# A change to a kernel

A Trainium2 kernel in raw Bass. Each change is traced through the code before it is run; then its result is given, and at the end why.

## The inputs

From the reference program:

~~~python
D_MODEL = 1024
BATCH = 1
SEQ = 1024
DEPTH = 2
N_MEM = 256
D_MAIN = D_MODEL
N_POOL_GROUPS = 4
POOL_WINDOWS = (2, 4, 8, 16)
POOL_GROUP = D_MAIN // N_POOL_GROUPS
FOX_HEADS = 16
FOX_HEAD_DIM = D_MAIN // FOX_HEADS
MEM_HEADS = 4
MEM_HEAD_DIM = 128
D_MEM = MEM_HEADS * MEM_HEAD_DIM
D_MIX = D_MAIN + D_MEM
D_IN = 2 * D_MIX
N_A = DEPTH // 2
N_B = DEPTH - N_A
Q_BLOCK = 128
ALPHA = (2 * DEPTH) ** 0.25
BETA = (8 * DEPTH) ** -0.25
LN_EPS = 1e-5
DEPTH_2 = 1
MIX_WIDTH = D_MODEL
GMLP_WIDTH = MIX_WIDTH // 2
RWKV_WIDTH = MIX_WIDTH - GMLP_WIDTH
HEAD_DIM = 64
GMLP_HEADS = GMLP_WIDTH // HEAD_DIM
RWKV_HEADS = RWKV_WIDTH // HEAD_DIM
CHUNK = 128
DECAY_LORA = 32
ICLR_LORA = 32
GATE_LORA = 96
RWKV_PROJ = 3 * RWKV_WIDTH + DECAY_LORA + ICLR_LORA + GATE_LORA
IN_WIDTH = 2 * GMLP_WIDTH + RWKV_PROJ
N_GROUPS = 4
EXPERTS_PER_GROUP = 8
N_EXPERTS = N_GROUPS * EXPERTS_PER_GROUP
TOP_K = 2
EXPERT_HIDDEN = 512
MOE_BLOCK = 128
RMS_EPS = 1e-6
GN_EPS = 64e-5
def setup_inputs(seed=0):
    out = dict(first_inputs(seed))
    for name, value in second_inputs(seed + 1).items():
        if name != "x":
            out[name + "_2"] = value
    return out
def setup_inputs(seed=0):
    import zlib
    import numpy as np
    out = dict(_drawn_inputs(seed))
    spreads = {}
    factors = {'mem': 2.888,
     'w_mem_kv': 2.747,
     'pool_scale': 3.359,
     'ada_b_2': 4.137,
     'norm1_g_2': 3.245,
     'gmlp_ln_w_2': 8.0,
     'gmlp_ln_b_2': 8.0,
     'gmlp_bs_2': 3.234,
     'rwkv_w2_2': 8.0,
     'rwkv_k_k_2': 21.809,
     'rwkv_k_a_2': 4.827,
     'rwkv_gn_w_2': 8.0,
     'rwkv_gn_b_2': 39.903,
     'norm2_g_2': 3.248,
     'router_group_b_2': 8.0,
     'router_expert_b_2': 25.15}
    for name, (base, spread) in spreads.items():
        noise = np.random.default_rng([zlib.crc32(name.encode()), seed]).standard_normal(out[name].shape)
        drawn = base * np.exp(spread * noise) if base else spread * noise
        out[name] = __import__('jax').numpy.asarray(drawn.astype(out[name].dtype))
    for name, factor in factors.items():
        out[name] = (out[name] * factor).astype(out[name].dtype)
    return out
~~~

## The kernel

This version passes the check below. Parts that the changes do not touch are left out, as marked.

~~~python
import math
from contextlib import ExitStack
import concourse.bass as bass
from concourse import mybir
F32 = mybir.dt.float32
F32R = mybir.dt.float32r
BF16 = mybir.dt.bfloat16
I32 = mybir.dt.int32
U32 = mybir.dt.uint32
ALU = mybir.AluOpType
ACT = mybir.ActivationFunctionType
X = mybir.AxisListType.X
P = 128
D = 1024
S = 1024
NT = S // P
ND = D // P
# ... lines 18 to 24 left out
N_MEM = 256
NM = N_MEM // P
# ... lines 27 to 37 left out
        self.banks, self.full, self.free = banks, full, free
        self.n, self.at = 0, {}
    def take(self, key):
        self.at[key] = self.n
        self.n += 1
        before = self.n - len(self.banks)
        return self.banks[self.at[key] % len(self.banks)], (before if before > 0 else None)
    def next(self):
        before = self.n + 1 - len(self.banks)
        return self.banks[self.n % len(self.banks)], (before if before > 0 else None)
    def nth(self, key):
        return self.at[key] + 1
# ... lines 50 to 53 left out
        self.sem, self.n = sem, 0
# ... lines 55 to 60 left out
        self.nc, self.ctx = nc, ctx
        self.of_stage = None
    def sem(self, name):
        if self.of_stage is None:
            return self.ctx.enter_context(self.nc.semaphore(name))
        self.of_stage.append(self.nc.alloc_semaphore(name=name))
        return self.of_stage[-1]
# ... lines 68 to 73 left out
    def sb(self, name, shape, dt=F32, ctx=None, **options):
        return (ctx or self.ctx).enter_context(self.nc.sbuf_tensor(name, shape, dt, **options))
# ... lines 76 to 79 left out
    bank, free = ring.next()
# ... lines 81 to 83 left out
class SplitX:
    def __init__(self, nc, E, name):
        self.nc, self.E = nc, E
        self.hi_set = E.sem(name + "_x_hi_set")
# ... lines 88 to 90 left out
    def rest(self, dve):
        E = self.E
        for d in range(ND):
            dve.wait_ge(self.hi_set, d + 1)
            self.nc.vector.tensor_tensor(E.x_lo[:, d, :], E.xT[:, d, :], E.x_hi[:, d, :].bitcast(F32), ALU.subtract)
class SplitProducts:
    def __init__(self, nc, E, name, st, used):
        self.nc, self.E, self.used = nc, E, used
        self.slots = [E.sb(f"{name}_{i}", [P, ND, P], ctx=st) for i in range(2)]
        self.landed = [E.sem(f"{name}_landed{i}") for i in range(2)]
        self.hi, self.lo = ([E.sb(f"{name}_{x}{i}", [P, ND, P], F32R, ctx=st) for i in range(2)] for x in ("hi", "lo"))
        self.hi_set, self.split = E.sem(name + "_hi_set"), E.sem(name + "_split")
        self.ahead = len(E.w0_hi)
    def load(self, sp, n, src):
        if n >= self.ahead + 2:
            sp.wait_ge(self.split, n - self.ahead - 1)
        sp.dma_start(self.slots[n % 2][:], src).then_inc(self.landed[n % 2], 16)
    def split_weights(self, pool, end):
        for n in range(self.ahead, end):
# ... lines 110 to 112 left out
            pool.wait_ge(self.landed[b], 16 * ((n - self.ahead) // 2 + 1))
            self.nc.gpsimd.tensor_copy(self.hi[b][:], self.slots[b][:]).then_inc(self.hi_set, 1)
            pool.wait_ge(self.hi_set, n - self.ahead + 1)
            self.nc.gpsimd.tensor_tensor(self.lo[b][:], self.slots[b][:], self.hi[b][:].bitcast(F32), ALU.subtract).then_inc(self.split, 1)
    def project(self, pe, bank, n, hf):
        E, cols = self.E, slice(hf * HALF, (hf + 1) * HALF)
# ... lines 119 to 128 left out
def stage_constants(nc, E, A):
    with ExitStack() as st:
        mem_rows = E.sb("mem_rows", [P, NM, D], ctx=st)
# ... lines 132 to 138 stand in the diff
        small_landed = E.sem("small_landed")
        const_set = E.sem("const_set")
        groups = [("mem", m, h) for m in range(NM) for h in range(2)]
        groups += [("x", t, h) for t in range(NT) for h in range(2)]
# ... lines 143 to 149 stand in the diff
                sp.dma_start(E.pool_scale[:], A["pool_scale_cols"]).then_inc(small_landed, 16)
# ... lines 151 to 156 left out
            def _(pool):
                nc.gpsimd.memset(E.ident[:], 0.0).then_inc(id_set, 1)
                nc.gpsimd.memset(E.causal[:], 0.0).then_inc(id_set, 1)
                pool.wait_ge(id_set, 2)
                nc.gpsimd.affine_select(out=E.ident[:], in_=E.ident[:], compare_op=ALU.not_equal, fill=1.0, base=0,
                                        pattern=[[-1, P]], channel_multiplier=1).then_inc(id_set, 1)
                nc.gpsimd.affine_select(out=E.causal[:], in_=E.causal[:], compare_op=ALU.is_ge, fill=MASKED, base=0,
                                        pattern=[[-1, P]], channel_multiplier=1).then_inc(id_set, 1)
                for g, w in enumerate(POOL_WINDOWS):
                    nc.gpsimd.iota(E.icount[:, g, :], pattern=[[1, PAD]], base=1, channel_multiplier=0,
                                   allow_small_or_imprecise_dtypes=True).then_inc(const_set, 1)
            @block.tensor
# ... lines 169 to 176 stand in the diff
                        pe.wait_ge(x_landed2, 16)
# ... lines 178 to 180 left out
                    rows = mem_rows if what == "mem" else x_rows
# ... lines 182 to 209 left out
def stage_memory_kv(nc, E, A):
    with ExitStack() as st:
        halves, landed = E.kv_w, E.kv_landed
        ring = Ring(E.banks, E.sem("mkv_full"), E.sem("mkv_free"))
        split = SplitX(nc, E, "kv")
        with nc.Block() as block:
# ... lines 216 to 247 left out
            def _(pool):
                hi_set = E.sem("w0_first_hi_set")
# ... lines 250 to 259 left out
        self.nc, self.E, self.ringA, self.ringD = nc, E, ringA, ringD
# ... lines 261 to 352 left out
        ringA = Ring(E.banks[0:4], E.sem("l0A_full"), E.sem("l0A_free"))
        ringD = Ring(E.banks[4:8], E.sem("l0D_full"), E.sem("l0D_free"))
# ... lines 355 to 488 left out
        self.nc, self.E, self.ring, self.rows_set, self.to, self.scale, self.shift = nc, E, ring, rows_set, to, scale, shift
        self.rows = [E.sb(f"{name}_rows{i}", [P, D], ctx=st) for i in range(2)]
# ... lines 491 to 526 left out
def stage_out(nc, E, A, layer, rows_in, rows_out, modulate=False, whole=NY):
# ... lines 528 to 552 left out
        ringD = Ring(E.banks[0:4], E.sem("outD_full" + n), E.sem("outD_free" + n))
        ringA = Ring(E.banks[4:8], E.sem("outA_full" + n), E.sem("outA_free" + n))
# ... lines 555 to 702 left out
class Forget:
    def __init__(self, nc, E, A, ring, room, st):
        self.nc, self.E, self.A, self.ring = nc, E, A, ring
# ... lines 706 to 709 left out
        self.landed, self.stored = E.sem("wf_landed"), E.sem("cum_stored")
# ... lines 711 to 724 left out
        nc, E = self.nc, self.E
# ... lines 726 to 734 left out
    def softplus(self, act):
        nc, e, of = self.nc, self.e, self.set
# ... lines 737 to 742 left out
    def biased(self, dve, link):
        V, ring, of = self.nc.vector, self.ring, self.set
# ... lines 745 to 751 left out
    def sums(self, dve, link):
        V, of = self.nc.vector, self.set
# ... lines 754 to 757 left out
def stage_fox(nc, E, A):
# ... lines 759 to 761 left out
    with ExitStack() as st:
        land = E.sb("w1_land", [P, ND, P], ctx=st)
        w_hi, w_lo = E.w1_hi, E.w1_lo
# ... lines 765 to 775 left out
        ident, causal = (E.sb(f"fox_{x}", [P, P], BF16, ctx=st) for x in ("ident", "causal"))
# ... lines 777 to 794 left out
        of_slot = {}
# ... lines 796 to 818 left out
        def values_of(n):
# ... lines 820 to 826 stand in the diff
                def project(k, d0, d1):
# ... lines 828 to 905 left out
            def _(sp):
                def load_w(m):
                    wait(sp, w_split, m - FIRST)
                    sp.dma_start(land[:], columns(*loads[m])).then_inc(w_landed, 16)
                def load_ncum(hd):
                    if hd >= 2:
                        sp.wait_ge(score_free, 2 * (NT * (hd // 2) - 1) + hd % 2 + 1)
# ... lines 913 to 920 stand in the diff
                        for j in range(2):
                            load_ncum(2 * loads[m][1] + j)
                wo_rows = A["w_out"][1].rearrange("(c p) n -> p c n", p=P)
# ... lines 924 to 932 stand in the diff
                nc.gpsimd.tensor_copy(causal[:], E.causal[:]).then_inc(mask_set, 1)
                for m in range(FIRST, len(loads)):
# ... lines 935 to 937 left out
                    nc.gpsimd.tensor_copy(w_hi[b][:], land[:]).then_inc(w_hi_set, 1)
                    pool.wait_ge(w_hi_set, m - FIRST + 1)
                    nc.gpsimd.tensor_tensor(w_lo[b][:], land[:], w_hi[b][:].bitcast(F32), ALU.subtract).then_inc(w_split, 1)
# ... lines 941 to 1055 left out
def stage_memory_and_gates(nc, E, A, layer):
    n = f"{layer}"
    with ExitStack() as st:
        NW = 4
        with ExitStack() as raw:
            w = E.w1 + [E.sb(f"wm_{i}", [P, ND, P], ctx=raw) for i in range(2, NW)]
        w_lo = E.w1_lo + [E.sb(f"wm_lo{i}", [P, ND, P], F32R, ctx=st) for i in range(2, NW)]
        w_hi = E.w1_hi
        landed = E.w1_landed + [E.sem(f"wm_landed{i}") for i in range(2, NW)]
        w_hi_set, w_split = E.sem("wm_hi_set"), E.sem("wm_split")
        qT = [E.sb(f"mem_qT{i}", [P, S], ctx=st) for i in range(2)]
        ringA = Ring(E.banks[0:4], E.sem("mA_full"), E.sem("mA_free"))
        ringD = Ring(E.banks[4:8], E.sem("mD_full"), E.sem("mD_free"))
        attn = MemoryAttention(nc, E, layer, ringA, ringD, st)
        mod = Modulation(nc, E, A, ringD, st)
# ... lines 1071 to 1250 left out
HD = 64
NPAIR = RW // P
C = 64
# ... lines 1254 to 1266 left out
        self.nc, self.E, self.A, self.ring = nc, E, A, ring
        self.w = [E.sb(f"ada_{i}", [P, self.HD_, HALF], ctx=st) for i in range(2)]
        self.landed = [E.sem(f"ada_landed{i}") for i in range(2)]
# ... lines 1270 to 1273 left out
        self.rows = [E.sb(f"gate_rows{i}", [P, HALF], ctx=st) for i in range(2)]
# ... lines 1275 to 1278 left out
        A, gain = self.A, self.gain
        for to, src in ((self.c_cols[:], A["c_2_cols"]), (self.b[:], A["ada_b_2_cols"]),
                        (gain[:, 0:ND], A["norm1_g_2_cols"]), (gain[:, ND:2 * ND], A["norm2_g_2_cols"])):
# ... lines 1282 to 1302 left out
        V, to = self.nc.vector, self.sum[g % self.SUMS][:]
# ... lines 1304 to 1321 left out
        nc, E, part = self.nc, self.E, self.sum[g % self.SUMS]
        bank, free = self.ring.take(("ada", g))
# ... lines 1324 to 1331 left out
    def take(self, dve, link, g):
        V, E, ring = self.nc.vector, self.E, self.ring
        dve.wait_ge(ring.full, ring.nth(("ada", g)))
        bank = ring.bank(("ada", g))
        if g in self.GATES:
            i, hf = self.GATES.index(g) // 2, g % 2
            dve.wait_ge(self.b_landed[hf], 16 * (i + 1))
            link(dve, V.tensor_tensor(self.rows[hf][:], bank[:], self.rows[hf][:], ALU.add))
            dve.sem_inc(ring.free, 1)
            dve.sem_inc(self.rows_set, 1)
        else:
            V.tensor_tensor(E.mod[:, 4 * g:4 * g + 4], bank[:, 0:4], self.b[:, 4 * g:4 * g + 4], ALU.add).then_inc(ring.free, 1)
    def gains(self, dve, link):
        V, E, ring = self.nc.vector, self.E, self.ring
# ... lines 1346 to 1349 left out
def stage_rwkv_pairs(nc, E, A):
    with ExitStack() as st:
        NW = 3
# ... lines 1353 to 1373 left out
        full = E.sb("m_full", [P, P], ctx=st)
# ... lines 1375 to 1379 left out
        W = NT * C
        abT, akT, rbT, rkT, Xm, XT, T1 = (E.sb(x, [P, 2, W], ctx=st) for x in ("abT", "akT", "rbT", "rkT", "Xm", "XT", "LX"))
        L = E.sb("L", [P, LEVELS, 2, W], ctx=st)
        aAV, GH = (E.sb(x, [P, 2, NT, 2 * HD], ctx=st) for x in ("aAV", "GH"))
# ... lines 1384 to 1386 left out
        ringA = Ring(E.banks[0:4], E.sem("rwA_full"), E.sem("rwA_free"))
        ringD = Ring(E.banks[4:8], E.sem("rwD_full"), E.sem("rwD_free"))
# ... lines 1389 to 1394 stand in the diff
        win = w_in[:, :, 2 * GW:]
        KIND = "rkv"
        fill = {("small", 0): 1, ("first", 0): 3}
        for c in range(NPAIR):
            fill |= {("X", c): 1, ("ak", c): 1, ("GH", c): 1, ("N", c): 1}
# ... lines 1400 to 1423 left out
        chunks = [(t, slice(q * C, (q + 1) * C)) for t in range(NT) for q in range(2)]
        of = lambda t: slice(t * C, (t + 1) * C)
        other = lambda rows: slice(C - rows.start, P - rows.start)
        with nc.Block() as block:
            @block.tensor
            def _(pe):
                def take(ring, key):
                    bank, free = ring.take(key)
# ... lines 1432 to 1437 stand in the diff
                            bank = take(ringA, ("lora", i, hf))
# ... lines 1439 to 1534 left out
                def tail(c):
# ... lines 1536 to 1546 left out
                    pe.wait_ge(ringA.free, ringA.nth(("GH", c, 1, 1)))
                    heads = [slice(j * HD, (j + 1) * HD) for j in range(2)]
                    halves = [slice(q * C, (q + 1) * C) for q in range(2)]
                    of_tiles = [(q, rows, j, o) for q, rows in enumerate(halves) for j, o in enumerate(heads)]
# ... lines 1551 to 1557 left out
                    for t in range(NT):
                        for q, rows, j, o in of_tiles:
                            nc.tensor.matmul(banks[q][o, of(t)], tok["b"][rows, t, o], GH[rows, j, t, HD:2 * HD], start=True, stop=False)
                        for q, rows, j, o in of_tiles:
                            last = nc.tensor.matmul(banks[q][o, of(t)], tok["k"][rows, t, o], tok["v"][rows, t, o], start=False, stop=True)
# ... lines 1563 to 1574 stand in the diff
                            for j in range(2):
                                cols = slice((t % UNITS) * P + j * HD, (t % UNITS) * P + (j + 1) * HD)
                                for rows in halves:
                                    nc.tensor.matmul(bank[rows, cols], rbT[rows, j, of(t)], GH[rows, j, t, HD:2 * HD], start=True, stop=False)
# ... lines 1579 to 1584 stand in the diff
                for name, *args in script:
# ... lines 1586 to 1588 left out
            def _(sp):
# ... lines 1590 to 1618 left out
                        load(m)
# ... lines 1620 to 1625 stand in the diff
                def tail(c):
                    fill_("GH", c)
                    fill_("N", c)
                    sp.wait_ge(ringD.free, ringD.nth(("Q", c, 1)))
                    sp.wait_ge(ringA.free, ringA.nth(("Yi", c, 1)))
# ... lines 1631 to 1636 stand in the diff
                load_uv(0)
# ... lines 1638 to 1656 left out
                for name, *args in script:
                    if name in steps:
                        steps[name](*args)
                    if name == "fill" and args[0] == "level" and args[1] == NPAIR - 1:
# ... lines 1661 to 1666 stand in the diff
            @block.gpsimd
# ... lines 1668 to 1720 left out
            def _(act):
                def got(key):
# ... lines 1723 to 1728 stand in the diff
                            if i > 0 and hf == 0:
# ... lines 1730 to 1939 left out
                        V.tensor_tensor(chunk(QTs, q), u3(ringD.bank(("Q", c, q))), chunk(r[c % 2][:], q), ALU.add).then_inc(ringD.free, 1)
# ... lines 1941 to 1951 left out
EXPERTS = N_GROUPS * PER_GROUP
TOP_K = 2
EH = 512
ASSIGNED = S * TOP_K
OVER = (ASSIGNED - 1) // P
BLOCKS = EXPERTS + OVER
LOOPED = EXPERTS + 1
def stage_mix(nc, E, A, rows_in, rows_out, normed_out):
    H = GW // HD
    NR = N_GROUPS + EXPERTS
    with ExitStack() as st:
        sb = lambda name, shape, dt=F32: E.sb(name, shape, dt, ctx=st)
# ... lines 1964 to 1971 left out
        STREAMS = ("n", "mt", "uv", "qt", "yi", "v")
        stream = {x: [sb(f"s_{x}{i}", [P, 2 * GW if x == "uv" else 512]) for i in range(2)] for x in STREAMS}
        landed = {x: [E.sem(f"s_{x}_landed{i}") for i in range(2)] for x in STREAMS}
# ... lines 1975 to 1993 left out
        ringA = Ring(E.banks[0:2], E.sem("mixA_full"), E.sem("mixA_free"))
        ringO = Ring(E.banks[2:4], E.sem("mixO_full"), E.sem("mixO_free"))
        ringD = Ring(E.banks[4:8], E.sem("mixD_full"), E.sem("mixD_free"))
# ... lines 1997 to 2003 left out
        with nc.Block() as block:
            @block.tensor
            def _(pe):
                def take(ring, key):
                    bank, free = ring.take(key)
                    wait(pe, ring.free, free)
                    return bank
# ... lines 2011 to 2146 left out
                    sp.wait_ge(sems["rows"], t + 1)
# ... lines 2148 to 2179 left out
            def _(pool):
                pool.wait_ge(w_landed["ws"], 16)
                nc.gpsimd.affine_select(out=ws[:], in_=ws[:], compare_op=ALU.is_ge, fill=0.0, base=0,
                                        pattern=[[0, H], [-1, P]], channel_multiplier=1).then_inc(sems["tril"], 1)
            @block.scalar
            def _(act):
                def got(key):
                    act.wait_ge(ringA.full, ringA.nth(key))
                    return ringA.bank(key)
# ... lines 2189 to 2232 left out
            def _(dve):
# ... lines 2234 to 2238 left out
                def got(key):
                    dve.wait_ge(ringD.full, ringD.nth(key))
                    return ringD.bank(key)
# ... lines 2242 to 2329 left out
                        ins.then_inc(sems["rows"], 1)
# ... lines 2331 to 2344 left out
                for t in range(NT + 5):
# ... lines 2346 to 2367 left out
                    if 5 <= t:
                        V.tensor_tensor(E.logits[:, t - 5, :], got(("r", t - 5))[:, 0:NR], E.rb[:], ALU.add).then_inc(ringD.free, 1)
# ... lines 2370 to 2374 left out
UP_PIECES, DOWN_PIECES = ("g0", "g1", "u0", "u1"), ("d0", "d1")
PIECES = UP_PIECES + DOWN_PIECES
SPLIT_PIECES = ("g0", "g1", "u0", "u1", "d0", "d1")
def stage_experts(nc, E, A, normed, x_rows):
    NR = N_GROUPS + EXPERTS
    with ExitStack() as st:
        sb = lambda name, shape, dt=F32: E.sb(name, shape, dt, ctx=st)
# ... lines 2382 to 2390 left out
        ovexp = sb("ovexp", [P, OVER + 1])
        iota_j = sb("iota_j", [P, P])
        before = sb("before", [P, P])
        token_id = sb("token_id", [P, NT])
        slot, part_i, block_i = (sb(x, [P, NT], I32) for x in ("slot", "part_i", "block_i"))
# ... lines 2396 to 2408 stand in the diff
        x_hi, x_lo = [sb("e_x_hi0", [P, ND, P], F32R), odd[1]], [sb("e_x_lo0", [P, ND, P], F32R), odd[2]]
# ... lines 2410 to 2420 left out
        R = {x: E.sem("route_" + x) for x in ("consts", "gsub", "gexp", "ssub", "sexp", "both", "ranks", "places", "table", "idx", "over", "masks", "at_weight", "of_slot", "xm0", "xh0", "xl0", "xm1")}
        two = lambda name: [E.sem(f"{name}{i}") for i in range(2)]
        xg_in, y_out = (two(x) for x in ("xg_landed", "y_stored"))
        landed, hi_set, lo_set = ({x: E.sem(f"{n}_{x}") for x in SPLIT_PIECES} for n in ("landed", "hi_set", "lo_set"))
# ... lines 2425 to 2427 left out
        O = {x: E.sem("over_" + x) for x in steps + ("hi_set", "lo_set", "xg_landed", "y_stored", "through")}
        gate_b, up_b, xT_b, hT_b, down_b, rank_b = E.banks[0], E.banks[1], E.banks[2:4], E.banks[4], E.banks[5:7], E.banks[7]
# ... lines 2430 to 2433 left out
        def piece_of(x, e):
            n = (NHC if x[0] == "d" else ND) // 2
            half = int(x[1])
            return views[x[0]][bass.ds(e, 1), :, half * n:(half + 1) * n, :].rearrange("o p c n -> p (o c) n")
        def chunks(ap, x):
            return ap.rearrange("p (c n) -> p c n", n=D if x[0] == "d" else EH)
        def kept_in(x, b):
            return "g" + x[1] if x[0] == "d" and isinstance(b, int) and b == LOOPED - 1 else x
        def need(eng, sem, value):
            if not isinstance(value, int) or value > 0:
                eng.wait_ge(sem, value)
        def blocks_in_turn(eng, step):
# ... lines 2446 to 2452 left out
        def blocks_filled(eng):
            eng.wait_ge(R["over"], 1)
            return eng.value_load(n_over[0:1, 0:1], min_val=0, max_val=OVER)
        def further_blocks(eng, filled, begin, step, end=None):
# ... lines 2457 to 2462 left out
        with nc.Block() as block:
            @block.sync
            def _(sp):
                first_over = []
                def expert(b):
                    if isinstance(b, int) and b == EXPERTS:
                        if not first_over:
                            sp.wait_ge(R["over"], 1)
                            first_over.append(sp.value_load(ovexp_i[0:1, 0:1], min_val=0, max_val=EXPERTS - 1))
# ... lines 2472 to 2479 stand in the diff
                sp.wait_ge(xg_in[0], 16)
                for x in UP_PIECES:
# ... lines 2482 to 2484 left out
                def step(b, s):
                    last = isinstance(b, int) and b + 2 >= LOOPED
                    if not last:
                        for x in UP_PIECES:
                            load(x, b + 2)
                    if not (isinstance(b, int) and b + 1 >= LOOPED):
                        for x in DOWN_PIECES:
                            load(x, b + 1)
                    if isinstance(b, int) and b + 1 == LOOPED:
                        for x in UP_PIECES:
                            sp.wait_ge(lo_set[x], LOOPED)
                        gain_ahead()
                def load_further(j):
                    e = sp.value_load(ovexp_i[0:1, bass.ds(j + 1, 1)], min_val=0, max_val=EXPERTS - 1)
                    for x in SPLIT_PIECES:
                        sp.dma_start(chunks(land[x][:], x), piece_of(x, e)).then_inc(landed[x], 16)
                blocks_in_turn(sp, step)
                filled = blocks_filled(sp)
                def begin():
                    for x in SPLIT_PIECES:
                        sp.wait_ge(landed[x], 16 * LOOPED)
                        sp.wait_ge(lo_set[x], LOOPED)
                    sp.wait_ge(E.gain_landed, 16)
                def further(j):
# ... lines 2509 to 2516 left out
            def _(pe):
# ... lines 2518 to 2525 left out
                nc.tensor.matmul(rank_b[:, 0:NT * EXPERTS], before_r, flat, start=True, stop=True).then_inc(R["ranks"], 1)
# ... lines 2527 to 2603 left out
                def down_of(b):
                    pe.wait_ge(M["h_lo_set"], b + 1)
                    need(pe, M["y_set"], b)
                    down(M["down_full"], lambda x: pe.wait_ge(lo_set[x], b + 1), lambda x: kept_in(x, b))
                blocks_in_turn(pe, step)
                filled = blocks_filled(pe)
# ... lines 2610 to 2612 left out
                def further(j):
                    split = lambda x: pe.wait_ge(O["lo_set"], j * len(SPLIT_PIECES) + SPLIT_PIECES.index(x) + 1)
# ... lines 2615 to 2627 left out
                further_blocks(pe, filled, lambda: pe.wait_ge(M["y_set"], LOOPED), further)
            @block.gpsimd
            def _(pool):
                own = E.sem("route_pool")
                nc.gpsimd.iota(iota_j[:], pattern=[[1, P]], base=0, channel_multiplier=0,
                               allow_small_or_imprecise_dtypes=True).then_inc(R["consts"], 1)
                nc.gpsimd.memset(before[:], 0.0).then_inc(own, 1)
                pool.wait_ge(own, 1)
                nc.gpsimd.affine_select(out=before[:], in_=before[:], compare_op=ALU.is_gt, fill=-1.0, base=0,
# ... lines 2637 to 2649 stand in the diff
                    pool.wait_ge(M["y_set"], b + 1)
# ... lines 2651 to 2653 left out
                for b in range(LOOPED):
                    if b >= 2:
                        pool.wait_ge(M["xT_full"], 2 * (b - 1))
# ... lines 2657 to 2667 stand in the diff
                        if j >= 1:
                            pool.wait_ge(O["xT_full"], 2 * j)
                        gather(xg[0][:], LOOPED + j).then_inc(O["xg_landed"], 16)
                        pool.wait_ge(O["y_set"], j + 1)
                        add(LOOPED + j, yb[0]).then_inc(O["y_stored"], 16)
                        pool.wait_ge(O["y_stored"], 16 * (j + 1))
            @block.scalar
            def _(act):
# ... lines 2676 to 2683 left out
                def hi(x, b):
                    if kept_in(x, b) != x:
                        act.wait_ge(M["gate_full"], LOOPED)
                    elif x in free:
                        need(act, free[x], b)
                    elif isinstance(b, int) and b == 0:
                        act.wait_ge(R["of_slot"], 1)
# ... lines 2691 to 2697 stand in the diff
                for x in UP_PIECES:
# ... lines 2699 to 2733 left out
                blocks_in_turn(act, step)
                filled = blocks_filled(act)
                def further(j):
                    for n, x in enumerate(SPLIT_PIECES):
                        act.wait_ge(landed[x], j * 16 + 16 * (LOOPED + 1))
                        nc.scalar.copy(w_hi[x][:], land[x][:]).then_inc(O["hi_set"], 1)
                    act.wait_ge(O["xm_set"], j + 1)
                    nc.scalar.copy(x_hi[0][:], xm[0][:]).then_inc(O["x_hi_set"], 1)
                    act.wait_ge(O["gate_full"], j + 1)
# ... lines 2743 to 2745 left out
                further_blocks(act, filled, lambda: act.wait_ge(M["down_full"], 2 * LOOPED), further)
            @block.vector
            def _(dve):
# ... lines 2749 to 2754 left out
                each = lambda ap, n: ap.rearrange("p (t o) -> p t o", o=1).broadcast_to([P, NT, n])
# ... lines 2756 to 2762 stand in the diff
                    link(dve, V.scalar_tensor_tensor(marks, marks, float(n), over_t(iota_j[:, 0:n], n), ALU.mult, ALU.add))
                    link(dve, V.tensor_reduce(first[:], marks, X, ALU.min))
                    link(dve, V.tensor_tensor(one, over_t(iota_j[:, 0:n], n), each(first[:], n), ALU.is_equal))
                link(dve, V.tensor_reduce(best[:], gl, X, ALU.max))
                V.tensor_tensor(gexp[:], gl, each(best[:], N_GROUPS), ALU.subtract).then_inc(R["gsub"], 1)
# ... lines 2768 to 2775 left out
                V.tensor_tensor(sexp[:], sel[:], each(best[:], PER_GROUP), ALU.subtract).then_inc(R["ssub"], 1)
# ... lines 2777 to 2804 left out
                for k, (one32, expert) in enumerate(((one32a, expert1), (one32b, expert2))):
# ... lines 2806 to 2813 left out
                    link(dve, V.tensor_tensor(at_block[k][:], over_t(iota_j[:, 0:TABLE], TABLE), each(block_f[k][:], TABLE), ALU.is_equal))
                    link(dve, V.tensor_tensor(at_block[k][:], at_block[k][:].bitcast(F32), each(token_id[:], TABLE), ALU.mult))
                    for h in range(2):
# ... lines 2817 to 2827 stand in the diff
                    link(dve, V.tensor_tensor(gprob[:], top0[:], den[:], ALU.mult))
# ... lines 2829 to 2841 left out
                def lo_x(m, b, s):
                    dve.wait_ge(m["x_hi_set"], b + 1)
                    V.tensor_tensor(x_lo[s][:], xm[s][:], x_hi[s][:].bitcast(F32), ALU.subtract).then_inc(m["x_lo_set"], 1)
                def lo_h(m, b):
                    dve.wait_ge(m["h_hi_set"], b + 1)
                    V.tensor_tensor(h_lo[:], hT_b.rearrange("p (c n) -> p c n", n=P), h_hi[:].bitcast(F32), ALU.subtract).then_inc(m["h_lo_set"], 1)
                def results(m, b, s):
# ... lines 2849 to 2854 left out
                    V.scalar_tensor_tensor(yb[s][:], down_rows, of_slot[:, of_block], gate[:], ALU.mult, ALU.mult).then_inc(m["y_set"], 1)
# ... lines 2856 to 2860 left out
                V.tensor_tensor(x_lo[0][:, 0:4, :], xm[0][:, 0:4, :], x_hi[0][:, 0:4, :].bitcast(F32), ALU.subtract).then_inc(R["xl0"], 1)
                dve.wait_ge(M["x_hi_set"], 1)
                V.tensor_tensor(x_lo[0][:, 4:8, :], xm[0][:, 4:8, :], x_hi[0][:, 4:8, :].bitcast(F32), ALU.subtract).then_inc(M["x_lo_set"], 1)
# ... lines 2864 to 2878 left out
                    V.tensor_copy(n_over[:], upto[:, EXPERTS - 1:EXPERTS]).then_inc(R["over"], 1)
# ... lines 2880 to 2912 left out
                filled = blocks_filled(dve)
# ... lines 2914 to 2917 left out
                        V.tensor_tensor(w_lo[x][:], land[x][:], w_hi[x][:].bitcast(F32), ALU.subtract).then_inc(O["lo_set"], 1)
# ... lines 2919 to 2932 left out
        sb = lambda name, shape, dt=F32: E.sb(name, shape, dt, ctx=st)
# ... lines 2934 to 2967 left out
def build_program(nc, A):
    with ExitStack() as ctx:
        E = Env(nc, ctx)
        E.psum = ctx.enter_context(nc.psum_tensor("psum", [P, 8 * HALF], F32))
        E.banks = [E.psum[:, i * HALF:(i + 1) * HALF] for i in range(8)]
        E.dve_chain = E.sem("dve_chain")
        E.chain_n = 0
        E.kv_landed = [E.sem(f"mkv_landed{i}") for i in range(2)]
        E.out_stored = E.sem("out_stored")
        E.w0_landed = [E.sem(f"w0_first_landed{i}") for i in range(2)]
        E.wo_first_landed = [E.sem(f"wo_first_landed{i}") for i in range(2)]
        E.wo1_landed = [E.sem(f"wo1_ahead_landed{i}") for i in range(6)]
        E.w_lora_landed = E.sem("w_lora_ahead_landed")
        E.cx_landed = [E.sem(f"cx_landed{t}") for t in range(NT)]
        E.gain_landed = E.sem("final_gain_landed")
        E.mix_ahead = {x: E.sem("mix_ahead_" + x) for x in ("o", "ws", "ln", "small")}
        E.w1_landed = [E.sem(f"w1_landed{i}") for i in range(2)]
        E.ncum_rows = nc.dram_tensor("ncum_rows", (FOX_HEADS, S), F32, kind="Internal").ap()
# ... lines 2986 to 2990 left out
        E.ident = E.sb("ident", [P, P])
        E.ones = E.sb("ones", [P, P])
        E.eps_ln = E.sb("eps_ln", [P, 1])
        E.eps_rms = E.sb("eps_rms", [P, 1])
        E.eps_gn = E.sb("eps_gn", [P, 1])
        E.mod = E.sb("mod", [P, 6 * ND])
        E.mod_rows = E.sb("mod_rows", [P, 2 * ND])
        E.mod_dram = nc.dram_tensor("mod_by_row", (2, D), F32, kind="Internal").ap()
        E.causal = E.sb("causal", [P, P])
        E.icount = E.sb("icount", [P, len(POOL_WINDOWS), PAD])
        E.pool_scale = E.sb("pool_scale", [P, ND])
        E.b_forget = E.sb("b_forget_col", [FOX_HEADS, 1])
        E.gates = nc.dram_tensor("gate_rows_dram", (P, 2 * D), F32, kind="Internal").ap()
        E.v_dram, E.yi_dram = (nc.dram_tensor(x, (P, NT, RW), F32, kind="Internal").ap() for x in ("v_rows", "yi_rows"))
# ... lines 3005 to 3100 left out
~~~

## The check

Each version is built for the chip and then run in the instruction-level simulator with its race detector on. The run must end, and the outputs must be finite and agree with the reference within bounds. A version can fail by a data race, a semaphore race, a deadlock, NaN or inf, wrong values, a read of memory that it has not written, or a refusal by the build. The simulator fills memory that was never written with NaN and refuses most reads of bytes that still belong to an earlier tile.

## Change 1, to the kernel above

~~~diff
--- before.py
+++ after.py
@@ -132,7 +132,7 @@
         x_rows = E.sb("x_rows", [P, NT, D], ctx=st)
         x_landed = E.sem("x_landed")
         x_landed2 = E.sem("x_landed2")
-        mem_landed = E.sem("mem_landed")
+        mem_landed = [E.sem(f"mem_landed{m}") for m in range(NM)]
         id_set = E.sem("id_set")
         turned = Ring(E.banks[0:4], E.sem("turn_full"), E.sem("turn_free"))
         turned2 = Ring(E.banks[4:8], E.sem("turn2_full"), E.sem("turn2_free"))
@@ -143,7 +143,8 @@
         with nc.Block() as block:
             @block.sync
             def _(sp):
-                sp.dma_start(mem_rows[:], A["mem"].rearrange("o (m p) d -> p (o m) d", p=P)).then_inc(mem_landed, 16)
+                for m in range(NM):
+                    sp.dma_start(mem_rows[:, m, :], A["mem"][0, m * P:(m + 1) * P, :]).then_inc(mem_landed[m], 16)
                 xv = A["x"].rearrange("o (t p) d -> p (o t) d", p=P)
                 sp.dma_start(x_rows[:, 0:4, :], xv[:, 0:4, :]).then_inc(x_landed, 16)
                 sp.dma_start(x_rows[:, 4:8, :], xv[:, 4:8, :]).then_inc(x_landed2, 16)
@@ -169,8 +170,8 @@
             def _(pe):
                 pe.wait_ge(id_set, 4)
                 for n, (what, t, h) in enumerate(groups):
-                    if what == "mem" and n == 0:
-                        pe.wait_ge(mem_landed, 16)
+                    if what == "mem" and h == 0:
+                        pe.wait_ge(mem_landed[t], 16)
                     if what == "x" and h == 0 and t == 0:
                         pe.wait_ge(x_landed, 16)
                     if what == "x" and h == 0 and t == 4:
@@ -820,7 +821,6 @@
             if n % 2 or n == 0:
                 return None
             return (n - 1) // NT, ((n - 1) % NT) // 2
-        mod_moved = E.sem("mod_rows_moved")
         with nc.Block() as block:
             @block.tensor
             def _(pe):
@@ -913,8 +913,6 @@
                     sp.dma_start(ncum[hd % 2][:], E.ncum_rows[hd:hd + 1, :].broadcast_to([P, S])).then_inc(ncum_landed[hd % 2], 16)
                 for j in range(2):
                     load_ncum(j)
-                sp.dma_start(E.mod_dram.rearrange("i (k p) -> p i k", p=P), E.mod[:, 3 * ND:5 * ND].rearrange("p (i k) -> p i k", i=2),
-                             allow_slow_non_contiguous=True).then_inc(mod_moved, 16)
                 for m in range(FIRST, len(loads)):
                     load_w(m)
                     if loads[m] == ("v", loads[m][1]) and loads[m][1] > 0:
@@ -924,9 +922,6 @@
                 sp.wait_ge(ringP.full, ringP.nth(tuple(pieces[-1][:3])))
                 for i in range(6):
                     sp.dma_start(E.wo1[:, 2 * i:2 * i + 2, :], wo_rows[:, 2 * i:2 * i + 2, :]).then_inc(E.wo1_landed[i], 16)
-                sp.wait_ge(mod_moved, 16)
-                sp.dma_start(E.mod_rows[:].rearrange("p (i k) -> p i k", i=2), E.mod_dram.rearrange("i (p k) -> p i k", p=P)).then_inc(mod_moved, 16)
-                sp.wait_ge(mod_moved, 32)
             @block.gpsimd
             def _(pool):
                 nc.gpsimd.tensor_copy(ident[:], E.ident[:]).then_inc(mask_set, 1)
@@ -1389,6 +1384,7 @@
         w_uv = E.sb("w_uv", [P, ND, UVW], ctx=st)
         uv_rows = [E.sb(f"uv_rows{i}", [P, UVW], ctx=st) for i in range(2)]
         router_landed = E.sem("router_landed")
+        modT, modT_set, mod_moved = E.sb("modT", [2 * ND, P], ctx=st), E.sem("modT_set"), E.sem("mod_rows_moved")
         uv_landed, uv_stored = E.sem("w_uv_landed"), [E.sem(f"uv_stored{i}") for i in range(2)]
         S_ = {x: E.sem("rw_" + x) for x in ("shift", "sq", "cc", "front", "level", "exp1", "exp2", "exp3", "lora", "stored", "tanh", "rstore", "ab")}
         w_in = A["w_in_2"][0].rearrange("(c p) n -> p c n", p=P)
@@ -1432,6 +1428,8 @@
                     wait(pe, ring.free, free)
                     return bank
                 def lora():
+                    bank = take(ringA, ("mod",))
+                    nc.tensor.transpose(bank[0:2 * ND, 0:P], E.mod[:, 3 * ND:5 * ND], E.ident[:]).then_inc(ringA.full, 1)
                     pe.wait_ge(E.w_lora_landed, 16)
                     for i, (lo, n) in enumerate(LORAS):
                         for hf in range(NH):
@@ -1563,12 +1561,6 @@
                             if t == NT - 1 and j == 1:
                                 last.then_inc(ringD.full, 1)
                     fill_("N", c)
-                    banks = [take(ringD, ("Q", c, q)) for q in range(2)]
-                    for t in range(NT):
-                        for q, rows, j, o in of_tiles:
-                            last = nc.tensor.matmul(banks[q][o, of(t)], GH[rows, j, t, 0:HD], rbT[rows, j, of(t)], start=True, stop=True)
-                            if t == NT - 1 and j == 1:
-                                last.then_inc(ringD.full, 1)
                     for th in range(2):
                         bank = take(ringA, ("Yi", c, th))
                         for t in range(UNITS * th, UNITS * (th + 1)):
@@ -1579,6 +1571,12 @@
                                 for rows in halves:
                                     last = nc.tensor.matmul(bank[rows, cols], rkT[rows, j, of(t)], tok["v"][rows, t, heads[j]], start=False, stop=True)
                         last.then_inc(ringA.full, 1)
+                    banks = [take(ringD, ("Q", c, q)) for q in range(2)]
+                    for t in range(NT):
+                        for q, rows, j, o in of_tiles:
+                            last = nc.tensor.matmul(banks[q][o, of(t)], GH[rows, j, t, 0:HD], rbT[rows, j, of(t)], start=True, stop=True)
+                            if t == NT - 1 and j == 1:
+                                last.then_inc(ringD.full, 1)
                     fill_("Yi", c)
                 steps = {"lora": lora, "proj": proj, "small": small_, "sums": sums, "turn": turn, "A": a_part, "AV": av, "level": level, "tail": tail,
                          "fill": fill_}
@@ -1620,6 +1618,9 @@
                 def turn(c):
                     sp.wait_ge(ringA.free, ringA.nth(("tv", c, 1)))
                     sp.dma_start(E.v_dram[:, :, c * P:(c + 1) * P], tok["v"][:]).then_inc(S_["rstore"], 16)
+                    if c == 0:
+                        sp.wait_ge(ringA.free, ringA.nth(("mod",)))
+                        sp.dma_start(E.mod_dram.rearrange("i (k p) -> (i k) p", p=P), modT[:]).then_inc(mod_moved, 16)
                 def a_part(c):
                     for name in ("ab", "X", "ak", "rb", "rk"):
                         fill_(name, c)
@@ -1631,6 +1632,9 @@
                     for to, src in ((E.mt_dram, MTs), (E.n_dram, Ns), (E.qt_dram, QTs)):
                         sp.dma_start(to[:, c * S:(c + 1) * S], src).then_inc(S_["stored"], 16)
                     sp.dma_start(E.yi_dram[:, :, c * P:(c + 1) * P], Yi).then_inc(S_["stored"], 16)
+                    if c == 0:
+                        sp.wait_ge(mod_moved, 16)
+                        sp.dma_start(E.mod_rows[:].rearrange("p (i k) -> p i k", i=2), E.mod_dram.rearrange("i (p k) -> p i k", p=P)).then_inc(mod_moved, 16)
                     fill_("Yi", c)
                 for m in range(NW):
                     load(m)
@@ -1661,6 +1665,7 @@
                         ahead(args[2])
                 sp.wait_ge(S_["stored"], 64 * NPAIR)
                 sp.wait_ge(router_landed, 64)
+                sp.wait_ge(mod_moved, 32)
                 for i in range(2):
                     sp.wait_ge(uv_stored[i], 16 * (len(units) // 2))
                 sp.wait_ge(S_["rstore"], 16 * NPAIR)
@@ -1723,6 +1728,7 @@
                     act.wait_ge(ringA.full, ringA.nth(key))
                     return ringA.bank(key)
                 def lora():
+                    nc.scalar.copy(modT[:], got(("mod",))[0:2 * ND, 0:P]).then_inc(ringA.free, 1)
                     for i, (_, n) in enumerate(LORAS):
                         for hf in range(NH):
                             bank = got(("lora", i, hf))
@@ -2396,13 +2402,13 @@
         part, block_f = sb("part", [P, NT]), [sb(f"block_f{k}", [P, NT]) for k in range(TOP_K)]
         weight = [sb(f"weight{k}", [P, NT]) for k in range(TOP_K)]
         weight_hi, weight_lo = ([sb(f"weight_{x}{k}", [P, NT], F32R) for k in range(TOP_K)] for x in ("hi", "lo"))
-        unfilled, of_slot = sb("unfilled", [P, BLOCKS]), sb("of_slot", [P, BLOCKS])
+        of_slot = sb("of_slot", [P, BLOCKS])
         TABLE = BLOCKS + BLOCKS % 2
         at_block = [sb(f"at_block{k}", [P, NT, TABLE], F32R) for k in range(TOP_K)]
         PIECE = ND * EH // 2
         odd = [sb("xg1", [P, D]), sb("e_x_hi1", [P, ND, P], F32R), sb("e_x_lo1", [P, ND, P], F32R)]
         land = {x: sb("land_" + x, [P, PIECE]) for x in SPLIT_PIECES}
-        idx, row = (sb(x, [P, BLOCKS], I32) for x in ("idx", "row"))
+        row = sb("row", [P, BLOCKS], I32)
         ovexp_i, n_over = sb("ovexp_i", [P, OVER + 1], I32), sb("n_over", [P, 1], I32)
         w_hi, w_lo = ({x: sb(f"{h}_{x}", [P, PIECE], F32R) for x in SPLIT_PIECES} for h in ("hi", "lo"))
         xg, xm = [sb("xg0", [P, D]), odd[0]], [sb("e_xm", [P, ND, P])] * 2
@@ -2472,8 +2478,11 @@
                         return first_over[0]
                     return b
                 def load(x, b):
-                    need(sp, lo_set[x], b)
-                    sp.dma_start(chunks(land[x][:], x), piece_of(x, expert(b))).then_inc(landed[x], 16)
+                    if kept_in(x, b) != x:
+                        sp.wait_ge(lo_set[kept_in(x, b)], LOOPED)
+                    else:
+                        need(sp, lo_set[x], b)
+                    sp.dma_start(chunks(land[kept_in(x, b)][:], x), piece_of(x, expert(b))).then_inc(landed[x], 16)
                 for x in SPLIT_PIECES:
                     load(x, 0)
                 sp.dma_start(gate[:], E.gates[:, D:2 * D]).then_inc(gate_landed, 16)
@@ -2637,13 +2646,17 @@
                                         pattern=[[1, P]], channel_multiplier=-1).then_inc(R["consts"], 1)
                 nc.gpsimd.iota(e128[:], pattern=[[P, EXPERTS]], base=0, channel_multiplier=0,
                                allow_small_or_imprecise_dtypes=True).then_inc(own, 1)
-                nc.gpsimd.iota(token_id[:], pattern=[[P, NT]], base=1, channel_multiplier=1,
+                nc.gpsimd.iota(token_id[:], pattern=[[P, NT]], base=-2 * S, channel_multiplier=1,
                                allow_small_or_imprecise_dtypes=True).then_inc(own, 1)
                 nc.gpsimd.memset(keep, 1.0).then_inc(own, 1)
                 pool.wait_ge(own, 4)
                 nc.gpsimd.memset(keep.rearrange("p (e t) -> p e t", t=NT)[:, :, 0:1], 0.0).then_inc(R["consts"], 1)
+                nc.gpsimd.memset(xg[0][:], 0.0).then_inc(own, 1)
+                nc.gpsimd.memset(xg[1][:], 0.0).then_inc(own, 1)
+                pool.wait_ge(own, 6)
                 pool.wait_ge(R["idx"], 1)
-                gather = lambda to, b: nc.gpsimd.indirect_dma_start(to, None, normed[:, :], bass.IndirectOffsetOnAxis(ap=idx[:, b:b + 1], axis=0))
+                gather = lambda to, b: nc.gpsimd.indirect_dma_start(to, None, normed[:, :], bass.IndirectOffsetOnAxis(ap=row[:, b:b + 1], axis=0),
+                                                                   bounds_check=S - 1, oob_is_err=False)
                 add = lambda b, y: nc.gpsimd.indirect_dma_start(x_rows[:, :], bass.IndirectOffsetOnAxis(ap=row[:, b:b + 1], axis=0), y[:], None,
                                                                 bounds_check=S - 1, oob_is_err=False, compute_op=ALU.add)
                 def add_block(b):
@@ -2657,11 +2670,11 @@
                     gather(xg[b % 2][:], b).then_inc(xg_in[b % 2], 16)
                     if b >= 4:
                         add_block(b - 4)
+                pool.wait_ge(R["over"], 1)
+                filled = pool.value_load(n_over[0:1, 0:1], min_val=0, max_val=OVER)
                 for b in range(LOOPED - 4, LOOPED):
                     add_block(b)
                 pool.wait_ge(y_out[0], 16 * (EXPERTS // 2 + 1))
-                pool.wait_ge(R["over"], 1)
-                filled = pool.value_load(n_over[0:1, 0:1], min_val=0, max_val=OVER)
                 with pool.If(filled > 1):
                     pool.wait_ge(M["xT_full"], 2 * LOOPED)
                     for j in range(OVER - 1):
@@ -2691,7 +2704,7 @@
                     else:
                         need(act, M["down_full"], b * 2)
                     act.wait_ge(landed[x], b * 16 + 16)
-                    nc.scalar.copy(w_hi[kept_in(x, b)][:], land[x][:]).then_inc(hi_set[x], 1)
+                    nc.scalar.copy(w_hi[kept_in(x, b)][:], land[kept_in(x, b)][:]).then_inc(hi_set[x], 1)
                 def hi_x(b, s):
                     act.wait_ge(M["xm_set"], b + 1)
                     nc.scalar.copy(x_hi[s][:], xm[s][:]).then_inc(M["x_hi_set"], 1)
@@ -2756,7 +2769,7 @@
                 over_t = lambda ap, n: ap.rearrange("p (o n) -> p o n", o=1).broadcast_to([P, NT, n])
                 def lo(x, b):
                     dve.wait_ge(hi_set[x], b + 1)
-                    V.tensor_tensor(w_lo[kept_in(x, b)][:], land[x][:], w_hi[kept_in(x, b)][:].bitcast(F32), ALU.subtract).then_inc(lo_set[x], 1)
+                    V.tensor_tensor(w_lo[kept_in(x, b)][:], land[kept_in(x, b)][:], w_hi[kept_in(x, b)][:].bitcast(F32), ALU.subtract).then_inc(lo_set[x], 1)
                 def first_max(values, marks, one, n, top, first):
                     link(dve, V.tensor_reduce(top[:], values, X, ALU.max))
                     link(dve, V.tensor_tensor(marks, values, each(top[:], n), ALU.is_lt))
@@ -2817,11 +2830,9 @@
                         four = slice(h * NT // 2, (h + 1) * NT // 2)
                         V.tensor_tensor(at_part[k][:, four, :], over_t(iota_j[:], P)[:, four, :], each(part[:], P)[:, four, :], ALU.is_equal).then_inc(R["places"], 1)
                 dve.wait_ge(R["table"], 1)
-                V.tensor_scalar(idx[:], rank_b[:, 0:BLOCKS], -1.0, 0.0, ALU.add, ALU.max).then_inc(R["idx"], 1)
+                V.tensor_scalar(row[:], rank_b[:, 0:BLOCKS], float(2 * S), None, ALU.add).then_inc(R["idx"], 1)
                 lo("g0", 0)
                 lo("g1", 0)
-                link(dve, V.tensor_scalar(unfilled[:], rank_b[:, 0:BLOCKS], 0.0, float(4 * S), ALU.is_equal, ALU.mult))
-                link(dve, V.scalar_tensor_tensor(row[:], rank_b[:, 0:BLOCKS], -1.0, unfilled[:], ALU.add, ALU.add))
                 def weights():
                     link(dve, V.tensor_reduce(den[:], gexp[:], X, ALU.add))
                     link(dve, V.reciprocal(den[:], den[:]))
~~~

### Trace

1. The hunks, in order.
- `stage_constants`: `mem_landed` becomes one semaphore per 128 memory rows. There are two DMAs, and PE waits at each `h == 0`.
- `stage_fox`: both `mod_dram` DMAs and their waits are removed.
- rwkv allocations: `modT` [16, 128] (512 bytes per partition), `modT_set` and `mod_moved` are added.
- rwkv PE: a ("mod",) transpose goes first on ringA, and the Q products move behind Yi.
- rwkv SP: modT is stored to `mod_dram` in turn(0), reloaded to `mod_rows` in tail(0), with a final wait for 32.
- rwkv ACT: modT is copied out of the bank.
- experts: `unfilled` and `idx` are removed. `token_id` starts at -2048. `xg` is set to zero. The gather uses `row` with a bounds check. Pool's wait on R["over"] moves ahead of its last four adds. The down pieces of block 32 land in `land["g0"/"g1"]`.

2. Memory rows. The groups run (mem,0,0), (mem,0,1), (mem,1,0), (mem,1,1). PE waits `mem_landed[0]` at the first and `mem_landed[1]` at the third. Each semaphore has one DMA of 16. `mem_rows[:, m, :]` is [128,1024] and so is its source. The split is sound.

3. The mod path. `E.mod[:, 24:40]` is [128,16], so the transpose gives [16,128], which fits `bank[0:16, 0:128]` and modT. The store writes dram[i, k*128+p] from row i*8+k, column p. That is the layout of the removed strided DMA.
- mod is the first take in `lora`, and ACT's `lora` also frees it first, so the ringA order agrees within these functions.
- SP's turn(0) waits `ringA.free` for mod before reading modT. tail(0) waits 16 before reading DRAM, and the end waits 32. Both increments of `mod_moved` are therefore separated.
- The fox waits that were removed guarded only this transfer. Readers of `mod_rows` between the old and new places would be in unprinted lines.

4. Q behind Yi. Could a ring see a new order? Q is on ringD and Yi on ringA, and both fills keep their places: N, then `fill_("N")`, then Yi and Q, then `fill_("Yi")`. Each ring's own sequence is unchanged.
- Could Q now read overwritten data? It reads `GH[..., 0:HD]` and `rbT`, and Yi th=1 also reads `rbT` and the other half of GH after th=0 is full. SP's tail waits Q and Yi both.
- Matmuls complete in program order per the Trainium skill's TensorE page, so a later PE full count covers Q. The writers of the next pair's rbT are left out.

5. Row table. A filled slot sums one value token-2048, from -2048 to -1025. Adding 2048 gives 0..1023. An unfilled slot sums 0 and gives 2048, above `bounds_check=S - 1`, and is skipped by the gather and the add. These are integers of at most 11 significant bits. The row write increments R["idx"], which pool awaits before its first gather. The PSUM read with an immediate is legal on VectorE.

6. `xg` contents. `own` counts before 1, e128 and token_id 3, keep 4, then two memsets 6; `pool.wait_ge(own, 6)` covers both. Skipped rows thus hold zeros or finite older rows. Whether `keep` or the routing scratch is a view of `odd[0]` stands in lines left out. If it were, the memset of `xg[1]` before R["idx"] would collide.

7. R["over"] earlier in pool. SP already needs it for expert(32), at step 30. By then pool has gathered block 32, and the add for block 28 is behind it. No printed producer of `over` waits on the last four adds.

8. Down pieces of block 32, with LOOPED = 33. SP step 30 issues UP 32, then DOWN 31 after `lo_set["d0"]` reaches 31. SP step 31 skips UP, and `load("d0", 32)` now waits `lo_set["g0"] >= 33` instead of `lo_set["d0"] >= 32`.
- Is `land["g0"]` free? lo(g0,32) follows hi(g0,32), so both reads are over. That closes the data side.
- Is there a cycle? hi(g0,32) needs gate 31, and hi(d0,32) waits `gate_full` 33. None is visible.

9. Is `landed["d0"]` still safe? The removed wait did a second job. `lo_set["d0"] >= 32` meant ACT had passed `landed["d0"] >= 512` for block 31 before the DMA of block 32 could add 16. The new wait proves only that g0 of block 32 was converted. UP 32 was issued before DOWN 31, and the Trainium skill's DMA page states that completion is not FIFO per issuing engine. Landing of g0/32 therefore says nothing of d0/31.

10. What could still close it is ACT or DVE handling d0/31 before g0/32. Those step bodies are left out. The printed lines lean the other way. The existing `kept_in` branch replaces `down_full` 64 by `gate_full` 33, which gains only if gate 32 runs before down 31. SP's step also loads UP before DOWN. Both suggest the order UP 32, then DOWN 31 in the conversions.
- In that order the DMAs of d0/31 and d0/32 can both be in flight on `landed["d0"]`. ACT's wait for 512 can then be met partly by the later DMA's increments. The DMA page warns of exactly this for two DMAs in flight on one semaphore. The same holds for d1.

11. `gain_ahead` at b = 32 waits only the UP `lo_set` values, which no longer cover the d0 and d1 reads of land g0 and g1. Its destination is left out, so this stays a secondary risk. The further blocks wait `lo_set` for all six pieces and are covered.

12. Ranking. The most supported fault is the shared count on `landed["d0"]` and `landed["d1"]` at blocks 31 and 32. A data race through `gain_ahead` or an alias of `xg[1]` comes next, and both rest on unseen lines. The rest traces clean. The forecast is a semaphore race, with real doubt because the ACT and DVE step order is not printed.

Verdict before the run: it fails with a semaphore race (chance of passing: 42 in 100).

### Result

The version failed with a semaphore race.

~~~text
SemaphoreRace: Activation (I-24071) waits for semaphore $156 landed_d0 >= 512, which can be met by SP (I-21987) (incremented it to 512) and also by SP (I-21991) (incremented it to 528): on hardware the wait may pass after either.
~~~

## Trying a fix

Steps 9 and 10 found it: SP (I-21987) is the d0 load of block 31, raising landed_d0 to 512, and SP (I-21991) that of block 32, raising it to 528. Activation's wait for 512 lacks an order between them. A wait in `load` on block 31's landing supplies it for d1 too.

~~~diff
--- before.py
+++ after.py
@@ -2480,4 +2480,5 @@
                 def load(x, b):
                     if kept_in(x, b) != x:
+                        sp.wait_ge(landed[x], 16 * b)
                         sp.wait_ge(lo_set[kept_in(x, b)], LOOPED)
                     else:
~~~

SP now issues the block 32 load of d0 or d1 only after `landed` reaches 512, so its increments follow every increment that Activation's wait counts. The new wait needs only loads already issued in step 30, so it adds no cycle, and the early landing in `land["g0"]` and `land["g1"]` stays. A hidden fault in `gain_ahead` or in an alias of `xg[1]` remains possible on left-out lines. Chance of passing: 80 in 100.

The patched version failed with a data race.

~~~text
RaceCondition: Single-core race (core 0)
WRITE(final_gain) without proper synchronization with prior op WRITE(land_g0) that updates landed_d0 to 528, but this WRITE only waited on landed_d0 >= 512 since its last clear or decrement (81 increments before that are not counted). Both are SDMA packets (numbered per (queue, engine) ring, over the whole run, in the order their producers registered them): prior is packets on HWDGE queue of SP (qSPDynamicHW) engines 0,1,2,3,4,5,6,7,8,9,10,11,12,13,14,15 (#568 on engine 0); current is packets on HWDGE queue of SP (qSPDynamicHW) engines 0,1,2,3,4,5,6,7,8,9,10,11,12,13,14,15 (#570 on engine 0):  [cut]
[cut]
~~~

### A second try, on top of the first

The semaphore race is gone, and the run shows a fault that it hid. The current write is the gain's DMA into `final_gain`; the prior one is the write of land_g0 that raises landed_d0 to 528, the d0 load of block 32. Both are on the SP queue, which does not order two writes. The message, cut at the end, implies that the two destinations share bytes. At step 32 SP waits `lo_set` of `UP_PIECES` only before `gain_ahead()`, and its last wait on landed_d0 was for 512. Change 1 set this off by sending down pieces of block 32 to `land["g0"]` and `land["g1"]`. The gain needs the last reads of those bytes to be over: `lo_set` at 33 for all six pieces. Waiting on `landed` alone would leave the reads open.

~~~diff
--- before.py
+++ after.py
@@ -2502,5 +2502,5 @@
                             load(x, b + 1)
                     if isinstance(b, int) and b + 1 == LOOPED:
-                        for x in UP_PIECES:
+                        for x in SPLIT_PIECES:
                             sp.wait_ge(lo_set[x], LOOPED)
                         gain_ahead()
~~~

The 33rd count on `lo_set["d0"]` comes after DVE's subtraction, which follows Activation's copy and its wait for 528, so the gain is ordered after the load and both reads; d1 likewise. `begin` already waits the same six counts, and all loads are issued by then, so no cycle is likely. No memory is added. Races at the further blocks or an alias of `xg[1]` remain possible. Chance of passing: 86 in 100.

The patched version passed the check.

The run confirms that the patched version, not run on a chip, is free of both races. It cures them and keeps block 32's down pieces in `land["g0"]` and `land["g1"]`. It gives up having the loads of blocks 31 and 32 in flight together on one down piece. Semaphores of their own for the last down pieces would keep that overlap. No run left out only the gain's wait on `lo_set["d1"]`, and the extent of `final_gain` is not printed, so the need for that wait is not proven.

## Why change 1 failed

For a wait for at least a count, an uncounted increment is safe when it is ordered after the wait, or after the increments that the wait counted; ordered after neither, it races if the wait can also be met by it in place of a counted one. Before the change, `need(sp, lo_set[x], b)` put load 32 behind ACT's conversion of d0/31, and so behind ACT's wait.

The second fault has a different rule. Within one ring a later packet's write comes after an earlier packet's read, but not after an earlier write, so two loads into the same bytes need a wait between them. Before the change only UP loads wrote `land["g0"]` and `land["g1"]`, and the UP waits before `gain_ahead()` covered those.

By the Trainium skill's DMA page, completion is not FIFO per issuing engine, and two DMAs in flight on one semaphore can fill each other's count. A chip could therefore copy part of d0/31 stale (not run).

The trace in hindsight. The forecast was right. Steps 8 and 9 decided it: the removed `lo_set["d0"] >= 32` had also protected the wait for 512.

Step 10 leaned on the unprinted ACT and DVE bodies. The result settles its doubt: if ACT had always waited for d0/31 before converting g0/32, the new wait would have closed the race.

Step 11 ranked `gain_ahead` as a secondary risk because its destination is not printed. The first try's run showed that the risk was real: `final_gain` shares bytes with `land_g0`. Step 6's doubt about an alias of `xg[1]` also rested on left-out lines. The patched version passed without a repair there.

To carry over. When a load is redirected to another buffer and its wait is replaced, check whether the old wait also kept that load's increment behind the consumer's previous wait on the same completion semaphore. If it did, the load's increment must again be ordered after that wait, or after the increments that the wait counts, or go to a semaphore of its own. Check as well that whatever is next written over the new buffer's bytes waits for the redirected load and its readers.
